# A change to a kernel

A Trainium2 kernel in Tile. Each change is traced through the code before it is run; then its result is given, and at the end why.

## The inputs

From the reference program:

~~~python
D_MODEL = 1024
BATCH = 1
SEQ = 256
DEPTH = 1
N_MEM = 256
EPS = 1e-6
MLSTM_HEADS = 4
MLSTM_HEAD_DIM = D_MODEL // MLSTM_HEADS
MLSTM_DIM = MLSTM_HEADS * MLSTM_HEAD_DIM
MLSTM_CHUNK = 128
CONV_WIDTH = 4
SGU_GROUPS = 8
SGU_GROUP_DIM = D_MODEL // SGU_GROUPS
SGU_DIM = SGU_GROUPS * SGU_GROUP_DIM
SGU_CHUNK = 128
N_BRANCH = 2
IN_WIDTHS = (2 * MLSTM_DIM, MLSTM_DIM, MLSTM_DIM, MLSTM_HEADS, MLSTM_HEADS, SGU_DIM, SGU_DIM, N_BRANCH * D_MODEL)
IN_DIM = sum(IN_WIDTHS)
SPLIT_POINTS = tuple(int(s) for s in np.cumsum(IN_WIDTHS)[:-1])
XATTN_HEADS = 4
XATTN_HEAD_DIM = D_MODEL // XATTN_HEADS
XATTN_DIM = XATTN_HEADS * XATTN_HEAD_DIM
MOE_GROUPS = 4
EXPERTS_PER_GROUP = 8
N_EXPERTS = MOE_GROUPS * EXPERTS_PER_GROUP
MOE_TOPK = 2
EXPERT_FF = D_MODEL // 2
MOE_BLOCK = 128
GRID_W = 64
CTX_LEN = 256
D_HYENA = 512
HYENA_ORDER = 2
FILTER_EMB = 33
FILTER_WIDTH = 64
FILTER_TARGET = 1e-2
FAST_DECAY_PCT = 0.3
SLOW_DECAY_PCT = 1.5
N_HEADS = 4
HEAD_DIM = 64
def setup_inputs(seed=0):
    out = dict(first_inputs(seed))
    for name, value in second_inputs(seed + 1).items():
        if name != "x":
            out[name + "_2"] = value
    return out
def setup_inputs(seed=0):
    import zlib
    import numpy as np
    out = dict(_drawn_inputs(seed))
    spreads = {}
    factors = {'norm_mix_g': 3.42,
     'b_gate': 8.0,
     'conv_b': 48.899,
     'mh_norm_g': 4.691,
     'sgu_norm_g': 5.064,
     'b_s': 4.104,
     'norm_x_g': 7.07,
     'norm_mem_g': 8.0,
     'b_rg': 64.0,
     'b_re': 37.744,
     'norm_f_g': 8.532,
     'b_ada_2': 3.325,
     'g_mix_post_2': 34.407,
     'g_ffn_pre_2': 2.725,
     'g_ffn_post_2': 36.074,
     'hy_conv_b_2': 28.69,
     'hy_f_b1_2': 18.183,
     'hy_f_b2_2': 19.125,
     'hy_f_b3_2': 4.639,
     'hy_f_freq_2': 25.343,
     'lambda_q1_2': 3.177,
     'lambda_k1_2': 170.824,
     'att_subln_g_2': 39.624,
     'norm_moe_g': 8.0,
     'w_rg': 3.051,
     'w_re': 3.004,
     'w1': 2.82,
     'g_mix_pre_2': 2.772,
     'hy_f_w1_2': 3.161,
     'hy_f_w2_2': 2.89,
     'hy_f_w3_2': 3.025,
     'lambda_q2_2': 8.0,
     'lambda_k2_2': 64.0}
    for name, (base, spread) in spreads.items():
        noise = np.random.default_rng([zlib.crc32(name.encode()), seed]).standard_normal(out[name].shape)
        drawn = base * np.exp(spread * noise) if base else spread * noise
        out[name] = __import__('jax').numpy.asarray(drawn.astype(out[name].dtype))
    for name, factor in factors.items():
        out[name] = (out[name] * factor).astype(out[name].dtype)
    return out
~~~

## The kernel

This version passes the check below. Parts that the changes do not touch are left out, as marked.

~~~python
import math
from contextlib import ExitStack
import numpy as np
import concourse.bass as bass
import concourse.tile as tile
from concourse import mybir
F32 = mybir.dt.float32
F32R = mybir.dt.float32r
BF16 = mybir.dt.bfloat16
I32 = mybir.dt.int32
AF = mybir.ActivationFunctionType
OP = mybir.AluOpType
AX = mybir.AxisListType
PSUM = bass.MemoryType.PSUM
P = 128
# ... lines 16 to 81 left out
def body(nc, tc, I, out, dbg=None):
    with ExitStack() as ctx:
        _body(nc, tc, I, out, ctx, dbg or {})
def _body(nc, tc, I, out, ctx, dbg):
    V, A, G, T = nc.vector, nc.scalar, nc.gpsimd, nc.tensor
    traced = []
    cst = ctx.enter_context(tc.tile_pool(name="cst", bufs=1))
    NA = 5
    wpA = ctx.enter_context(tc.tile_pool(name="wpA", bufs=NA))
    wk = ctx.enter_context(tc.tile_pool(name="wk", bufs=1))
# ... lines 92 to 103 left out
        return wk.tile(list(shape), dt, name=name, tag="xT" + g, bufs=2)
# ... lines 105 to 125 left out
    def wload(src, k, n):
        v = wtile(k, n)
        nc.sync.dma_start(v, src.rearrange("(k p) n -> p k n", p=P))
# ... lines 129 to 131 left out
    def bcast(pl, src, n, off=0, eng=None, name=None, **kw):
        t = pl.tile([P, n], F32, name=name or "bc", **kw)
        (eng or nc.gpsimd).dma_start(t, bass.AP(tensor=src.tensor, offset=src.offset + off, ap=[[0, P], [1, n]]))
        return t
    mixctx = ExitStack()
    wk.tile([P, 8], F32, name="home", tag="rs8", bufs=4)
# ... lines 138 to 140 left out
    wk.tile([P, 2, 2], F32, name="home", tag="ss4", bufs=2)
# ... lines 142 to 177 left out
    ident, ones = ca[:, 0:P], ca[:, P:2 * P]
    bif = bcast(cst, I["b_if"], 8, name="bif")
    after, pend, last = [], [], {}
# ... lines 181 to 189 left out
        return wk.tile([P, D], BF16, name="junk", tag="junk", bufs=1)
    def sumsq(src, name="ss"):
        ss = wk.tile([P, 2], F32, name=name, tag="ss", bufs=4)
        for t in range(2):
            A.activation(junk(), src[:, t, :], AF.Square, accum_out=ss[:, t:t + 1])
        return ss
    def hilo(hi, lo, src, sc=1.0):
        A.activation(hi, src, AF.Copy, scale=sc)
        V.scalar_tensor_tensor(lo, src, sc, f(hi), op0=OP.mult, op1=OP.subtract)
    def lo_of(lo, hi, src, g_, b):
        tb = wk.tile([P, S], F32, name="tb", tag="tb", bufs=1)[:, :lo.shape[1]]
        V.tensor_scalar(tb, src, g_, b, op0=OP.mult, op1=OP.add)
# ... lines 202 to 206 left out
    def rows_of(dst, gcol):
        for hf in range(2):
            p = smp("rbc")
            for k in range(4):
                T.matmul(p[:, k * P:(k + 1) * P], gcol[:, 4 * hf + k:4 * hf + k + 1].to_broadcast([P, P]), ident,
                         start=True, stop=True)
            V.tensor_copy(dst[:, hf * 512:(hf + 1) * 512], p)
    def tr4(nat, kk):
        p = tpp()
        for j in range(2):
            for t in range(2):
                T.transpose(p[:, j * S + t * P:j * S + (t + 1) * P], nat[:, t, (kk + j) * P:(kk + j + 1) * P], ident)
        return p.rearrange("p (k s) -> p k s", k=2)
    def tr_split(src, KB, gcol=None, sc=1.0, bcol=None, hl=None, name="t", g="A"):
        hi, lo = hl if hl else (xTt(name + "h", g), xTt(name + "l", g))
        for kk in range(0, KB, 2):
            pv = tr4(src, kk)
            if gcol is None:
                hilo(hi[:, kk:kk + 2, :], lo[:, kk:kk + 2, :], pv, sc)
                continue
            for j in range(2):
                k = kk + j
                if bcol is None:
                    hilo(hi[:, k, :], lo[:, k, :], pv[:, j, :], gcol[:, k:k + 1])
                else:
                    last["hi"] = A.activation(hi[:, k, :], pv[:, j, :], AF.Identity, bias=bcol[:, k:k + 1],
                                              scale=gcol[:, k:k + 1])
                    lo_of(lo[:, k, :], hi[:, k, :], pv[:, j, :], gcol[:, k:k + 1], bcol[:, k:k + 1])
        return hi, lo
    def split(w, n, place=None):
        if place:
            h, l = place()
        else:
            pl, nb = halves[0]
            halves.append(halves.pop(0))
            h = pl.tile([P, 512], F32R, name="wh", tag="wh", bufs=nb)
            l = pl.tile([P, 512], F32R, name="wl", tag="wl", bufs=nb)
        with tc.issue_after(last["sq"].ins) if "sq" in last else ExitStack():
            last["act"] = A.activation(h[:, :n], w, AF.Copy)
        last["dve"] = V.tensor_tensor(l[:, :n], w, f(h[:, :n]), op=OP.subtract)
        return h, l
    def dense(xh, xl, KB, ws, n, consume, ahead=None, tail=0):
        accs = [acc(), acc()]
        def products(k, t, h, l):
            s = slice(t * P, (t + 1) * P)
            p = accs[t][:, :n]
            T.matmul(p, xh[:, k, s], h[:, :n], start=k == 0, stop=False)
            T.matmul(p, xh[:, k, s], l[:, :n], start=False, stop=False)
            traced[:] = [T.matmul(p, xl[:, k, s], h[:, :n], start=False, stop=k == KB - 1)]
        held = []
        for k in range(KB):
            if ahead:
                ahead(k)
            held.append((k, split(ws[k // 4][:, k % 4, :], n)))
            if pend:
                pend.pop(0)()
            if k < KB - tail:
                for t in range(2):
                    products(k, t, *held[-1][1])
                held.pop()
            if k % 4 == 3 and after:
                after.pop(0)()
        for t in range(2):
            for k, hl in held:
                products(k, t, *hl)
            consume(t, accs[t][:, :n])
    def dense_T(xh, xl, KB, ws, n, consume, ahead=None):
        nb = n // P
        accs = [acc().rearrange("p (b s) -> p b s", b=2) for _ in range(0, nb, 2)]
        for k in range(KB):
            if ahead:
                ahead(k)
            h, l = split(ws[k // 4][:, k % 4, :], n)
            if pend:
                pend.pop(0)()
            for b in range(nb):
                s = slice(b * P, (b + 1) * P)
                p = accs[b // 2][:, b % 2, :]
                T.matmul(p, h[:, s], xh[:, k, :], start=k == 0 and b % 2 == 0, stop=False)
                T.matmul(p, h[:, s], xl[:, k, :], start=False, stop=False)
                T.matmul(p, l[:, s], xh[:, k, :], start=False, stop=k == KB - 1 and b in (nb - 1, b // 2 * 2 + 1))
            if k % 4 == 3 and after:
# ... lines 289 to 295 stand in the diff
            for k in range(8):
                sp[-1].append(split(ws[k // 4][:, k % 4, :], n, places[i_]))
# ... lines 298 to 309 stand in the diff
            if done:
                done(t)
    def in_pool(pl, bufs, n):
        def place():
            return [pl.tile([P, 512], F32R, name=nm, tag=nm, bufs=bufs) for nm in ("sh", "sl")]
        return [place] * n
    def tr_t(src, t, hi, lo, gcol, bcol):
        s = slice(t * P, (t + 1) * P)
# ... lines 318 to 324 stand in the diff
                A.activation(hi[:, k, s], pj, AF.Identity, bias=bcol[:, k:k + 1], scale=gcol[:, k:k + 1])
                lo_of(lo[:, k, s], hi[:, k, s], pj, gcol[:, k:k + 1], bcol[:, k:k + 1])
    def copy_to(dst, **kw):
        def c(t, p):
            A.activation(dst[:, t, :], p, AF.Copy, **{k: v[:, t:t + 1] for k, v in kw.items()})
        return c
    class pe_after:
        def __enter__(self):
            self.c = tc.issue_after(traced[-1].ins) if traced else ExitStack()
            return self.c.__enter__()
        def __exit__(self, *a):
            return self.c.__exit__(*a)
    mx = mixctx.enter_context(pool("mx"))
    halves[:] = [(wk, 4)] * 2 + [(mx, 2)]
    mx.tile([P, 16], F32, name="pad")
    def big(name, shape=(P, 2, D)):
        return mx.tile(list(shape), F32, name=name, tag="big", bufs=6)
    xh, xl = xm
    def x_hilo(k):
        hilo(xh[:, k, :], xl[:, k, :], xT0[:, k, :], col["norm_mix_g"][:, k:k + 1])
    for k in range(2):
        x_hilo(k)
    cbm = mx.tile([P, I["c_b"].shape[1]], F32, name="cbm")
    nc.sync.dma_start(cbm, I["c_b"])
    triu, maskT, maskN, sel127, nident = (cbm[:, k * P:(k + 1) * P] for k in range(5))
    rx = rsq(sumsq(x), 2, 1.0 / D, name="rx", pl=mx)
    rxh = mx.tile([P, 2], F32, name="rxh")
    V.tensor_scalar(rxh, rx, 0.5, None, op0=OP.mult)
    adac = cst.tile([P, 48, 2], F32, name="adac")
    mods = cst.tile([P, 7, 8], F32, name="mods")
    bada = col["b_ada_2"]
    def cond(pl, names):
        t = pl.tile([P, len(names), D], F32, name="cb")
        for i_, nm in enumerate(names):
            nc.gpsimd.dma_start(t[:, i_, :], bass.AP(tensor=I[nm].tensor, offset=I[nm].offset, ap=[[0, P], [1, D]]))
        return t
    def ada_steps(cb, n0, n1, k, tile_, ahead):
        w = {}
        ns = list(range(n0, n1, k))
        def load(i_):
            if i_ < len(ns):
                w[i_] = tile_()
                nc.gpsimd.dma_start(w[i_], I["l_waT"][ns[i_] * P:(ns[i_] + k) * P, :].rearrange("(k p) n -> p k n", p=P))
        def first():
            with tc.issue_after(last["act"].ins):
                A.activation(cb, cb, AF.Silu)
            with tc.issue_after(last["pool"].ins):
                for i_ in range(ahead):
                    load(i_)
        def step(i_):
            for b in range(k):
                n = ns[i_] + b
                for r_ in range(cb.shape[1]):
                    with tc.issue_after(last["dve"].ins):
                        V.scalar_tensor_tensor(junk(), w[i_][:, b, :], 1.0, cb[:, r_, :], op0=OP.mult, op1=OP.mult,
                                               accum_out=adac[:, n, r_:r_ + 1])
            load(i_ + ahead)
        return [first] + [lambda i_=i_: step(i_) for i_ in range(len(ns))]
    def make_mods():
        for r_ in range(2):
            V.tensor_tensor(adac[:, 0:16, r_], adac[:, 0:16, r_], bada[:, 0:16], op=OP.add)
            V.scalar_tensor_tensor(mods[:, r_, :], adac[:, 8:16, r_], 1.0, col["g_mix_pre_2"], op0=OP.add, op1=OP.mult)
            V.tensor_copy(mods[:, 5 + r_, :], adac[:, 0:8, r_])
    def make_mods2():
        V.tensor_tensor(adac[:, 16:40, 0], adac[:, 16:40, 0], bada[:, 16:40], op=OP.add)
        V.scalar_tensor_tensor(mods[:, 2, :], adac[:, 32:40, 0], 1.0, col["g_ffn_pre_2"], op0=OP.add, op1=OP.mult)
        V.tensor_tensor(mods[:, 3, :], adac[:, 16:24, 0], col["g_mix_post_2"], op=OP.mult)
    def make_mods3():
        V.tensor_tensor(adac[:, 40:48, 0], adac[:, 40:48, 0], bada[:, 40:48], op=OP.add)
        V.tensor_tensor(mods[:, 4, :], adac[:, 40:48, 0], col["g_ffn_post_2"], op=OP.mult)
    def none():
        pass
    with tc.issue_after(last["pool"].ins):
        cb = cond(mx, ("c_2", "c_ctx_2"))
    steps = ada_steps(cb, 0, 16, 1, lambda: wk.tile([P, 1, D], F32, name="waT", tag="xTB", bufs=2), 2)
    after += [none] * 5 + [steps[0], none]
    for i_ in range(1, 17, 2):
        after += [steps[i_], steps[i_ + 1], none]
    after.append(make_mods)
    cwc, cbc = col["conv_w"], col["conv_b"]
    rxr = mx.tile([P, S], F32, name="rxr")
    def row_of(dst, src):
        p = smp("row")
        for t in range(2):
            T.matmul(p[:, t * P:(t + 1) * P], src[:, t:t + 1].to_broadcast([P, P]), ident, start=True, stop=True)
        V.tensor_copy(dst, p[:, :S])
    def qk_chunk(ch):
# ... lines 412 to 428 left out
        dense_T(xh, xl, 8, wloads(w_in, ch * 512, 512) if ch else w_qk0, 512, c_qk,
# ... lines 430 to 432 left out
    def v_chunk(ch):
# ... lines 434 to 436 left out
        dense(xh, xl, 8, wloads(w_in, 2048 + ch * 512, 512), 512, c_v)
# ... lines 438 to 441 left out
    def gate_logits():
        pz = smp("pz")
        for k in range(8):
            T.matmul(pz[0:16, :S], whl[:, k, :], xh[:, k, :], start=k == 0, stop=False)
            T.matmul(pz[0:8, :S], whl[:, k, 0:8], xl[:, k, :], start=False, stop=k == 7)
# ... lines 447 to 449 left out
        for t in range(2):
            T.transpose(p[:, 16 * t:16 * t + 16], zT[:, t * P:(t + 1) * P], ident[0:16, 0:16])
# ... lines 452 to 471 left out
    sp = mx.tile([P, 2, 4], F32, name="sp")
    V.scalar_tensor_tensor(sp, zf, -1.0, zf, op0=OP.mult, op1=OP.max)
    A.activation(sp, sp, AF.Exp, scale=-1.0)
    A.activation(sp, sp, AF.Ln, bias=1.0)
    lf = mx.tile([P, 2, 4], F32, name="lf")
    V.scalar_tensor_tensor(lf, zf, 0.0, sp, op0=OP.min, op1=OP.subtract)
# ... lines 478 to 484 left out
    for c in range(2):
        pa = smp("pa")
        for h in range(4):
            T.matmul(pa[:, h * P:(h + 1) * P], a_[:, c, h:h + 1].to_broadcast([P, P]), ident, start=True, stop=True)
# ... lines 489 to 508 left out
    ws, iw = ex[:, 0, :], ex[:, 1, :]
# ... lines 510 to 531 left out
    for h in range(4):
        pk = tpp()
        for db in range(2):
            T.transpose(pk[:, db * P:(db + 1) * P], kT[:, 2 * h + db, 0:P], ident)
        kw = mx.tile([P, 256], F32, name="kw", tag="kw", bufs=2)
        V.tensor_scalar(kw, pk[:, :256], ws[:, h:h + 1], 1.0 / 16, op0=OP.mult, op1=OP.mult)
# ... lines 538 to 565 left out
    for base, dst in ((5128, vn), (4104, uu)):
        for ch in range(2):
            def c_g(t, p, ch=ch, dst=dst):
                A.activation(dst[:, t, ch * 512:(ch + 1) * 512], p, AF.Gelu_apprx_tanh, scale=rx[:, t:t + 1])
            dense(xh, xl, 8, wloads(w_in, base + ch * 512, 512), 512, c_g)
# ... lines 571 to 587 left out
    for ch in range(2):
# ... lines 589 to 593 left out
        dense(xh, xl, 8, wloads(w_in, 3072 + ch * 512, 512), 512, c_o)
    for br, dst in ((1, uu), (0, ya)):
        bg = bcast(mx, I["b_gate"], D, off=br * D, tag="gbc", bufs=2)
        for ch in range(2):
# ... lines 598 to 605 left out
            dense(xh, xl, 8, wloads(w_in, 6152 + br * D + ch * 512, 512), 512, c_gt)
# ... lines 607 to 611 left out
    kvctx = ExitStack()
    pp2 = kvctx.enter_context(pool("pp2", "right"))
    kTc, vc = pp2.tile([P, 4, S], F32, name="kTc"), pp2.tile([P, 2, 512], F32, name="vc")
    wbctx = ExitStack()
# ... lines 616 to 618 left out
    xactx = ExitStack()
# ... lines 620 to 650 left out
    for i_, c_ in enumerate((-1.0 / 16, 1.0 / 16)):
        G.tensor_scalar(sc1[:, i_, :], rx1, c_, None, op0=OP.mult)
    xh, xl = tr_split(x, 8, col["norm_x_g"], name="xx", g="B")
# ... lines 654 to 658 left out
    def queries(ch):
        def c_xq(i_, p):
            A.activation(qTx[:, 4 * ch + 2 * i_:4 * ch + 2 * i_ + 2, :], p, AF.Copy)
        dense_T(xh, xl, 8, W["w_xq", ch], 512, c_xq)
    def softmax(ch):
        for h in (2 * ch, 2 * ch + 1):
# ... lines 665 to 674 left out
            for t in range(2):
# ... lines 676 to 681 left out
                for mb in range(2):
                    T.transpose(p2[:, mb * S + t * P:mb * S + (t + 1) * P], pe[:, mb * P:(mb + 1) * P], ident)
# ... lines 684 to 712 left out
    for kk in range(0, 8, 2):
        pv = tr4(cx, kk)
        for j in range(2):
            k = kk + j
# ... lines 717 to 720 left out
    moctx = ExitStack()
# ... lines 722 to 738 left out
    def x_turn(kk):
        pv = tr4(x, kk)
        last["xma"] = A.activation(xmT[:, kk, :], pv[:, 0, :], AF.Copy, scale=g_moe[:, kk:kk + 1])
        last["xm"] = V.tensor_scalar(xmT[:, kk + 1, :], pv[:, 1, :], g_moe[:, kk + 1:kk + 2], None, op0=OP.mult)
# ... lines 743 to 745 left out
    def logits(hf):
        for k in range(4 * hf, 4 * hf + 4):
            for t in range(2):
                traced[:] = [T.matmul(lgp[:, 36 * t:36 * t + 36], xmT[:, k, t * P:(t + 1) * P], wr[:, k, :],
# ... lines 750 to 756 left out
    def ctx_k(n):
        for _ in range(min(n, len(kc_steps))):
            k, b = kc_steps.pop(0)
            traced[:] = [T.matmul(kc[b // 2][:, b % 2 * S:(b % 2 + 1) * S], wck[k // 4][:, k % 4, b * P:(b + 1) * P],
# ... lines 761 to 773 left out
    with pe_after():
# ... lines 775 to 779 left out
    with pe_after():
        for kk in (4, 6):
            x_turn(kk)
# ... lines 783 to 790 left out
    with pe_after():
        ctx_k(2)
    with pe_after():
# ... lines 794 to 800 left out
    def first_max(src, dst, desc, shape, name):
# ... lines 802 to 804 left out
        return m, [
            lambda: V.tensor_reduce(m, src, AX.X, OP.max),
            lambda: V.tensor_tensor(dst, src, m[tuple(ax)].to_broadcast([P] + shape), op=OP.is_equal),
# ... lines 808 to 821 left out
    for u, v in zip(s1, s0):
# ... lines 823 to 833 left out
    with pe_after():
        ctx_k(15)
    p = smp("pp")
    with pe_after():
        T.matmul(p[:, 0:32], striu, ea[:, 0, :], start=True, stop=True)
        T.matmul(p[:, 32:64], striu, ea[:, 1, :], start=True, stop=False)
        traced[:] = [T.matmul(p[:, 32:64], ones, ea[:, 0, :], start=False, stop=True)]
    with pe_after():
        T.matmul(p[:, 64:96], ones, ea[:, 0, :], start=True, stop=False)
        traced[:] = [T.matmul(p[:, 64:96], ones, ea[:, 1, :], start=False, stop=True)]
# ... lines 844 to 858 left out
    def gather(iot, d1, d2, xg, rs):
# ... lines 860 to 864 left out
        def block(k):
            p = (tpp if k % 2 else smp)("pxg")[:, :256]
            for t in range(2):
                for z_ in range(2):
                    traced[:] = [T.matmul(p, xn[z_][:, t, k * P:(k + 1) * P], hot[:, t, :], start=t + z_ == 0, stop=t + z_ == 2)]
            A.activation(xg[:, k, :], p, AF.Copy, scale=col["l_gmoe"][:, k:k + 1])
        def norms():
            p = smp("prs")
            for q in range(2):
                for t in range(2):
                    traced[:] = [T.matmul(p[:, q:q + 1], f(hot[:, t, q * P:(q + 1) * P]), rxm[:, t:t + 1], start=t == 0, stop=t == 1)]
# ... lines 876 to 888 left out
    with pe_after():
        ctx_k(8)
    for st_ in steps:
        with pe_after():
            st_()
    with pe_after():
# ... lines 895 to 901 left out
    def ctx_v(wv, cT):
        pv = [acc("cv") for _ in range(2)]
        for k in range(4):
            for t in range(2):
                traced[:] = [T.matmul(pv[t], cT[:, k, t * P:(t + 1) * P], wv[:, k, :], start=k == 0, stop=k == 3)]
        return pv
    with tc.issue_after(first_hot.ins):
# ... lines 909 to 916 left out
        for k, m in enumerate((m1a, m2a)):
# ... lines 918 to 928 left out
    def bc_rows(dst, src):
        p = smp("prow")
        for k in range(2):
            for t in range(2):
                traced[:] = [T.matmul(p[:, k * S + t * P:k * S + (t + 1) * P], src[:, k, t:t + 1].to_broadcast([P, P]), ident,
                            start=True, stop=True)]
        V.tensor_copy(dst, p.rearrange("p (k s) -> p k s", k=2))
    def combine(rw, sid, po, rs, done=None, parts=False):
# ... lines 937 to 945 left out
        hl = [None, None]
        def cut(hf):
            hl[hf] = [wk.tile([P, 512], F32R, name=n_, tag=g_, bufs=4) for n_, g_ in (("oth", "wh"), ("otl", "wl"))]
            hilo(*hl[hf], po[hf], gs[:, 0:1])
        def add(t, hf):
            p = smp("py") if t == 0 else tpp("py")
            for z_ in range(2):
                traced[:] = [T.matmul(p, ET[:, t * P:(t + 1) * P], hl[hf][z_], start=z_ == 0, stop=z_ == 1)]
            xs = x[:, t, hf * 512:(hf + 1) * 512]
            V.tensor_tensor(xs, p, xs, op=OP.add)
            if done:
                done(t, hf, xs)
# ... lines 958 to 975 left out
    def overflow(n_over):
        with tc.If(n_over > 0):
            octx = ExitStack()
# ... lines 979 to 999 left out
            for k, e in enumerate(Ek):
# ... lines 1001 to 1010 left out
            with tc.For_i(0, n_over, 1):
# ... lines 1012 to 1020 left out
                sgs = [wk.tile([P, 512], F32, name="osg%d" % st, tag="wh", bufs=4) for st in range(2)]
                hps = [[acc("oh%d%d" % (q, st)) for st in range(2)] for q in range(2)]
                for q, nm in enumerate(("w1", "w3")):
# ... lines 1024 to 1028 left out
                ohT = [wk.tile([P, 2, S], F32, name="ohT%d" % q, tag="wh", bufs=4) for q in range(2)]
                for st in range(2):
# ... lines 1031 to 1033 left out
                    for q in range(4):
                        traced[:] = [T.transpose(p[:, q * P:(q + 1) * P], sgs[st][:, q * P:(q + 1) * P], ident)]
# ... lines 1036 to 1055 left out
    pre = ExitStack()
    late = {}
    lam = cst.tile([P, 1], F32, name="lam")
    def lambdas():
# ... lines 1060 to 1065 left out
        traced[:] = [T.matmul(p[:, 0:1], ones[0:1, :], ls[:, 0:1], start=True, stop=True)]
        V.tensor_copy(lam, p[:, 0:1])
    def filters():
# ... lines 1069 to 1073 left out
        wc = late["wc"] = ExitStack()
# ... lines 1075 to 1079 left out
        fctx = late["fctx"] = ExitStack()
# ... lines 1081 to 1104 left out
        def inverse():
            hilo(*dfs, dft)
            for ri in range(2):
                p = tpp()
                for fb_ in range(2):
                    for t in range(2):
                        traced[:] = [T.transpose(p[:, fb_ * S + t * P:fb_ * S + (t + 1) * P], dft[:, ri, t, fb_ * P:(fb_ + 1) * P], ident)]
                A.activation(inv[:, ri], p.rearrange("p (b s) -> p b s", b=2), AF.Copy, scale=(1 - 2 * ri) / 256.0)
        def f1():
            p = smp("f1")
            traced[:] = [T.matmul(p[0:64, :S], w1, zT, start=True, stop=True)]
            h1 = st["h1"] = fp.tile([64, S], F32, name="fh1")
            sin_of(h1, p[0:64, :S], fb[:, 0:1], fb[:, 2:3])
        def f2():
            p = smp("f2")
            traced[:] = [T.matmul(p[0:64, :S], w2, st["h1"], start=True, stop=True)]
# ... lines 1121 to 1123 left out
        def f3(n):
# ... lines 1125 to 1127 left out
            for t in range(2):
                for d_ in range(2):
                    p = smp("f3")
                    traced[:] = [T.matmul(p, st["h2"][:, t * P:(t + 1) * P], w3[:, d_ * 512:(d_ + 1) * 512], start=True, stop=True)]
# ... lines 1132 to 1136 left out
            st["src"] = (sm_, hh[:, 1])
        def fH(n, ri):
            src = st["src"][ri]
            for fb_ in range(2):
                p = smp("fH")
                for t in range(2):
                    traced[:] = [T.matmul(p, dft[:, ri, t, fb_ * P:(fb_ + 1) * P], src[:, t, :], start=t == 0, stop=t == 1 and ri == 1)]
                if ri == 0:
                    for k in range(4):
                        traced[:] = [T.matmul(p[:, k * P:(k + 1) * P], col["hy_bias_2"][:, 4 * n + k:4 * n + k + 1].to_broadcast([P, P]),
                                    ident, start=False, stop=k == 3)]
                A.activation(Hf[:, n, ri, fb_, :], p, AF.Copy)
        for at, g_ in zip(((9, 1), (9, 2), (10, 1), (10, 2), (11, 1), (11, 2), (12, 1), (13, 1)),
# ... lines 1150 to 1168 left out
    def first_load(nm, e, kb, tag):
        src = erows(nm, e, kb * 4, 4)
        if tag == "xg":
            v = mo.tile([P, 4, 512], F32, name="w0", tag="xg", bufs=2)
            ts = [v[:, k, :] for k in range(4)]
            nc.sync.dma_start(v, src)
        else:
            ts = [wk.tile([P, 512], F32, name="w0", tag=tag, bufs=4) for k in range(4)]
            for k in range(4):
                nc.sync.dma_start(ts[k], src[:, k, :])
        early[nm, e, kb] = ts
    def norm_part(t, hf, xs):
# ... lines 1181 to 1187 left out
        for i_, v in enumerate((xs, xr)):
# ... lines 1189 to 1206 left out
    def up(j, nm, hps, kbs):
        s0 = (j % 2) * P
        for kb in kbs:
            we = [eload(nm, 2 * j + e, kb, 4, 512) for e in range(2)]
            for k in range(4):
                for e in range(2):
                    traced[:] = [T.matmul(hps[64 * e:64 * e + 64, :], xgs[j][0][:, 4 * kb + k, s0 + 64 * e:s0 + 64 * e + 64], we[e][k],
# ... lines 1214 to 1220 left out
    def turn(sg):
        p = tpp()
        for q in range(4):
            traced[:] = [T.transpose(p[:, q * P:(q + 1) * P], sg[:, q * P:(q + 1) * P], ident)]
# ... lines 1225 to 1227 left out
    def down(j, hT):
        po = [acc("po0"), acc("po1")]
        for kb in range(2):
            we = [eload("w2", 2 * j + e, kb, 2, 1024) for e in range(2)]
            for q in range(2):
                for hf in range(2):
                    for e in range(2):
                        traced[:] = [T.matmul(po[hf][64 * e:64 * e + 64, :], hT[:, 2 * kb + q, 64 * e:64 * e + 64],
                                    we[e][q][:, hf * 512:(hf + 1) * 512], start=kb + q == 0, stop=kb + q == 2)]
        return po
    def down_last(j, hT, done):
# ... lines 1239 to 1245 left out
        give = combine(rows[:, 0], slotc[:, j:j + 1], po, norm_of(j), done, parts=True)
        for hf, k0 in ((0, 0), (0, 2), (1, 0), (1, 2)):
            with pe_after():
                for k in range(k0, k0 + 2):
                    for e in range(2):
                        traced[:] = [T.matmul(po[hf][64 * e:64 * e + 64, :], hT[:, k, 64 * e:64 * e + 64],
                                    we[k // 2][e][:, k % 2, hf * 512:(hf + 1) * 512], start=k == 0, stop=k == 3)]
            if hf:
                with pe_after():
# ... lines 1255 to 1259 left out
    def after_down(j, po, done=None):
        with pe_after():
            combine(rows[:, 0], slotc[:, j:j + 1], po, norm_of(j), done)
    for j in range(NJ):
        if j == JO:
            with pe_after():
# ... lines 1266 to 1268 left out
            traced.clear()
            overflow(n_over)
            traced.clear()
# ... lines 1272 to 1276 left out
        with pe_after():
# ... lines 1278 to 1282 left out
        if hT is not None:
            with pe_after():
                po = down(j - 1, hT)
        if (j, 1) in hooks:
            with pe_after():
                hooks[j, 1]()
        h3 = acc("hw3")
        with pe_after():
            up(j, "w3", h3, (0, 1))
        V.tensor_tensor(by_row(sg, 4), by_row(sg, 4), in_block(h3, 4), op=OP.mult)
        if j == 0:
            lambdas()
            n_over = nc.values_load(novi[0:1, 0:1], min_val=0, max_val=7)
            with pe_after():
# ... lines 1297 to 1300 left out
        with pe_after():
            gather_some(4)
        if j == 4:
            wv = ctx_v_load(0)
            with pe_after():
                for t, p in enumerate(ctx_v(wv, cxT[:, 0:4, :])):
                    A.activation(vc[:, t, :], p, AF.Copy)
        if (j, 2) in hooks:
            with pe_after():
                hooks[j, 2]()
        with pe_after():
# ... lines 1312 to 1314 left out
    with pe_after():
# ... lines 1316 to 1332 left out
    xh, xl = tr_split(xs2, 8, mods[:, 0, :], bcol=mods[:, 5, :], name="x2", g="B")
# ... lines 1334 to 1342 left out
    hyctx = ExitStack()
# ... lines 1344 to 1349 left out
    steps = ada_steps(cb2, 16, 40, 1, lambda: hy.tile([P, 1, D], F32, name="waT", tag="waT", bufs=2), 2)
# ... lines 1351 to 1353 left out
    for ch in range(3):
# ... lines 1355 to 1361 left out
        dense_T(xh, xl, 8, wloads(w_in2, ch * 512, 512), 512, c_h)
# ... lines 1363 to 1365 left out
    for n in range(2):
        znh, znl = u4("znh", F32R), u4("znl", F32R)
        for t in range(2):
            p = tpp()
            for b in range(4):
                T.transpose(p[:, b * P:(b + 1) * P], zt[:, b, t * P:(t + 1) * P], ident)
# ... lines 1372 to 1390 left out
        for b2 in range(2):
            p = smp("iy")
            for j in range(2):
                b = 2 * b2 + j
                for q, yy in enumerate((Yr, Yi)):
# ... lines 1396 to 1408 left out
    for ch in range(2):
        nat = hy.tile([P, 2, 512], F32, name="qk2", tag="nat", bufs=1)
        dense(xh, xl, 8, wloads(w_in2, 1536 + ch * 512, 512), 512, copy_to(nat))
# ... lines 1412 to 1422 left out
        for kk in (0, 2):
            p = tr4(nat, kk)
            A.activation((qT2, kTn)[ch][:, kk:kk + 2, :], p, AF.Copy)
    aT6 = hy.tile([P, 6, 4, P], F32, name="aT6", tag="parts", bufs=1)
    aTs = [aT6[:, i_] for i_ in range(6)] + [hy.tile([P, 4, P], F32, name="aT%d" % i_) for i_ in range(2)]
    def softmaxes(t, h):
# ... lines 1429 to 1431 left out
        for j, kk in enumerate((kTn, kTc)):
            for i_ in range(2):
                r = slice(64 * i_, 64 * i_ + 64)
                T.matmul(ps_[i_][:, j * S:(j + 1) * S], qT2[r, h, t * P:(t + 1) * P], kk[r, h, :], start=True, stop=True)
# ... lines 1436 to 1444 left out
        for mb in range(4):
            T.transpose(p[:, mb * P:(mb + 1) * P], pe[:, 0, mb * P:(mb + 1) * P], ident)
        A.activation(aTs[4 * t + h], p.rearrange("p (m s) -> p m s", m=4), AF.Copy)
    for t in range(2):
        for h in range(4):
            softmaxes(t, h)
        if after:
            after.pop(0)()
    dense(xh, xl, 8, wloads(w_in2, 2560, 512), 512, copy_to(vn2))
    gts = [xTt("gts%d" % br, "A", F32) for br in range(2)]
    def gate(br, ch):
        def c_g2(i_, p):
            A.activation(gts[br][:, 4 * ch + 2 * i_:4 * ch + 2 * i_ + 2, :], p, AF.Tanh, scale=0.5)
        dense_T(xh, xl, 8, wloads(w_in2, 3072 + br * D + ch * 512, 512), 512, c_g2)
    gate(0, 0)
    oo = u4("oo")
    for t in range(2):
        po = acc("pao")
        for h in range(4):
            for mb in range(4):
                T.matmul(po[:, h * P:(h + 1) * P], aTs[4 * t + h][:, mb, :], (vn2, vc)[mb // 2][:, mb % 2, h * P:(h + 1) * P],
                         start=mb == 0, stop=mb == 3)
        V.tensor_scalar(oo[:, t, :], po, -2.0 ** 65, 2.0 ** 65, op0=OP.max, op1=OP.min)
        for h in range(4):
            A.activation(junk()[:, :P], oo[:, t, h * P:(h + 1) * P], AF.Square, scale=2.0 ** -40,
                         accum_out=os_[:, 4 * t + h:4 * t + h + 1])
    V.tensor_scalar(om, os_, 2.0 ** 48, None, op0=OP.is_lt)
    V.tensor_scalar(os_, os_, 2.0 ** 48 - 2.0 ** 24, None, op0=OP.min)
    r = rsq(os_, 8, 2.0 ** 73)
    V.tensor_tensor(r, r, om, op=OP.mult)
    for t in range(2):
        for h in range(4):
            o_ = oo[:, t, h * P:(h + 1) * P]
            V.tensor_scalar(o_, o_, r[:, 4 * t + h:4 * t + h + 1], None, op0=OP.mult)
    sub4 = hy.tile([P, 4], F32, name="sub4")
    V.tensor_scalar(sub4, col["att_subln_g_2"].to_broadcast([P, 4]), 1.0 - 0.2, None, op0=OP.mult)
    gate(0, 1)
    oh, ol = tr_split(oo, 4, sub4, hl=(u4("o2h", F32R, (P, 4, S)), u4("o2l", F32R, (P, 4, S))))
    gate(1, 0)
    gate(1, 1)
    mh2, ml2 = xTt("mx2h", "B"), xTt("mx2l", "B")
    for br, (bh, bl, wn) in enumerate(((z2h, z2l, "w_hy_up_2"), (oh, ol, "w_att_up_2"))):
        for ch in range(2):
            def c_up2(i_, p, ch=ch, br=br):
                s = slice(4 * ch + 2 * i_, 4 * ch + 2 * i_ + 2)
                g0, g_ = gts[0][:, s, :], gts[br][:, s, :]
                V.scalar_tensor_tensor(g_, g_, 1.0, p, op0=OP.add, op1=OP.mult)
                if br:
                    V.tensor_tensor(g_, g0, g_, op=OP.add)
                    hilo(mh2[:, s, :], ml2[:, s, :], g_, 0.5)
            dense_T(bh, bl, 4, wloads(I[wn][0], ch * 512, 512, KB=4), 512, c_up2)
    while after:
        after.pop(0)()
    hyctx.close()
    halves[:] = [(wk, 4)]
    pre.close()
    kvctx.close()
    set_ring([wpA] * NA)
    t2ctx = ExitStack()
    tp2 = t2ctx.enter_context(pool("t2"))
    def post(gcol):
        gb = tp2.tile([P, D], F32, name="gb", tag="bc", bufs=1)
        spread(gb, gcol)
        ys = [tp2.tile([P, D], F32, name="py", tag="py", bufs=2) for t in range(2)]
        ss = wk.tile([P, 2, 2], F32, name="ss4", tag="ss4", bufs=2)
        def use(ch):
            def c_p(t, p):
                A.activation(junk()[:, :512], p, AF.Square, accum_out=ss[:, t, ch:ch + 1])
                s = slice(ch * 512, (ch + 1) * 512)
                V.tensor_tensor(ys[t][:, s], p, gb[:, s], op=OP.mult)
            return c_p
        def add(t, n=D):
            s2 = wk.tile([P, 1], F32, name="s2", tag="ss", bufs=4)
            V.tensor_tensor(s2, ss[:, t, 0:1], ss[:, t, 1:2], op=OP.add)
            r = rsq(s2, 1, 1.0 / D)
            for s in (slice(c, c + n) for c in range(0, D, n)):
                V.scalar_tensor_tensor(x[:, t, s], ys[t][:, s], r, x[:, t, s], op0=OP.mult, op1=OP.add)
                yield s
        return use, add, ys
    use, add, ys = post(mods[:, 3, :])
    xh, xl = xTt("xfh", "A"), xTt("xfl", "A")
    def ffn_in(t):
        list(add(t))
        ss = wk.tile([P, 1], F32, name="ssf", tag="ss", bufs=4)
# ... lines 1529 to 1539 stand in the diff
    cb3 = cond(ff, ("c_2",))
    after += [none] * 3
    for st_ in ada_steps(cb3, 40, 48, 1, lambda: ff.tile([P, 1, D], F32, name="waT", tag="waT", bufs=1), 1):
        after += [st_, none]
    after.append(make_mods3)
    NK = DFF // P
    fh = ff.tile([P, NK, S], F32R, name="fh")
    fl = ff.tile([P, NK, S], F32R, name="fl")
    for c0 in range(0, DFF, 512):
        n = min(512, DFF - c0)
        sgt = ff.tile([P, 2, 512], F32, name="sgt", tag="sgt", bufs=2)
        def c_sg(t, p, sgt=sgt):
            A.activation(sgt[:, t, :p.shape[1]], p, AF.Silu)
        def c_up(t, p, sgt=sgt):
# ... lines 1554 to 1560 stand in the diff
            continue
        sT = sgt.rearrange("p t (b s) -> p (t b) s", b=2)
        def c_sgT(i_, p):
            A.activation(sT[:, 2 * i_:2 * i_ + 2, :], p, AF.Silu)
        def c_upT(i_, p):
            u = sT[:, 2 * i_:2 * i_ + 2, :]
            k = c0 // P + 2 * i_
            V.tensor_tensor(u, p, u, op=OP.mult)
            hilo(fh[:, k:k + 2, :], fl[:, k:k + 2, :], u)
        dense_T(xh, xl, 8, wg, n, c_sgT)
        dense_T(xh, xl, 8, wu, n, c_upT)
    while after:
        after.pop(0)()
    use, add, ys = post(mods[:, 4, :])
    for ch in range(2):
        dense(fh, fl, NK, wloads(I["w_ffn_down_2"][0], ch * 512, 512, KB=NK), 512, use(ch), tail=4 * ch)
    for t in range(2):
        for s in add(t, 512):
            nc.sync.dma_start(out[0, t * P:(t + 1) * P, s], x[:, t, s])
    t2ctx.close()
_INS = ["x", "mem", "norm_mix_g", "w_in", "b_gate", "b_if", "conv_w", "conv_b", "mh_norm_g", "sgu_norm_g", "w_s", "b_s",
        "w_out", "norm_x_g", "norm_mem_g", "w_xq", "w_xkv", "w_xo", "norm_moe_g", "w_rg", "b_rg", "w_re", "b_re", "w1",
        "w3", "w2", "norm_f_g", "c_2", "ctx_2", "c_ctx_2", "w_ada_2", "b_ada_2", "g_mix_pre_2", "g_mix_post_2",
        "g_ffn_pre_2", "g_ffn_post_2", "w_in_2", "hy_conv_w_2", "hy_conv_b_2", "hy_f_w1_2", "hy_f_b1_2", "hy_f_w2_2",
        "hy_f_b2_2", "hy_f_w3_2", "hy_f_b3_2", "hy_f_freq_2", "hy_bias_2", "lambda_q1_2", "lambda_k1_2", "lambda_q2_2",
        "lambda_k2_2", "att_subln_g_2", "w_hy_up_2", "w_att_up_2", "w_out_2", "w_ffn_gate_2", "w_ffn_up_2",
        "w_ffn_down_2"]
def kernel(**inputs):
    import concourse.bacc as _bacc
    from concourse.bass_utils import run_bass_kernel_spmd as _run
    nc = _bacc.Bacc("TRN2", target_bir_lowering=False, num_devices=1, dynamic_dma_scratch_size=8192)
    arrays, args = {}, {}
    for name, a in layout({n: inputs[n] for n in _INS}).items():
        arrays[f"in_{name}_dram"] = a
        args[name] = nc.dram_tensor(f"in_{name}_dram", a.shape, mybir.dt.from_np(a.dtype), kind="ExternalInput").ap()
    out = nc.dram_tensor("out_0_dram", (1, S, D), F32, kind="ExternalOutput").ap()
    with tile.TileContext(nc) as tc:
        body(nc, tc, args, out)
    r = _run(nc, [arrays], core_ids=[0])
    return r.results[0]["out_0_dram"]
~~~

## The check

Each version is built for the chip and then run in the instruction-level simulator with its race detector on. The run must end, and the outputs must be finite and agree with the reference within bounds. A version can fail by a data race, a semaphore race, a deadlock, NaN or inf, wrong values, a read of memory that it has not written, or a refusal by the build. The simulator fills memory that was never written with NaN and refuses most reads of bytes that still belong to an earlier tile. Tile gives a tile its slot at its first write; tiles of one tag take their slots in the order in which the code first writes them, while other ready work may be reordered; a deadlock over slots is found when the kernel is built.

## Change 1, to the kernel above

~~~diff
--- before.py
+++ after.py
@@ -289,7 +289,7 @@
                 after.pop(0)()
         for i, p in enumerate(accs):
             consume(i, p[:, :min(2, nb - 2 * i), :])
-    def dense_tm(xh, xl, chunks, places, done=None):
+    def dense_tm(xh, xl, chunks, places, done=None, amid=None):
         sp, i_ = [], 0
         for ws, n, _ in chunks:
             sp.append([])
@@ -298,12 +298,16 @@
                 i_ += 1
         for t in range(2):
             s = slice(t * P, (t + 1) * P)
-            for (ws, n, consume), hl in zip(chunks, sp):
+            for ci, ((ws, n, consume), hl) in enumerate(zip(chunks, sp)):
                 p = acc()[:, :n]
                 for k, (h, l) in enumerate(hl):
-                    T.matmul(p, xh[:, k, s], h[:, :n], start=k == 0, stop=False)
-                    T.matmul(p, xh[:, k, s], l[:, :n], start=False, stop=False)
-                    T.matmul(p, xl[:, k, s], h[:, :n], start=False, stop=k == 7)
+                    if (ci, k) == (len(chunks) - 1, 4) and amid and t in amid:
+                        with pe_after():
+                            amid[t]()
+                    with pe_after():
+                        T.matmul(p, xh[:, k, s], h[:, :n], start=k == 0, stop=False)
+                        T.matmul(p, xh[:, k, s], l[:, :n], start=False, stop=False)
+                        traced[:] = [T.matmul(p, xl[:, k, s], h[:, :n], start=False, stop=k == 7)]
                     if k % 4 == 3 and after:
                         after.pop(0)()
                 consume(t, p)
@@ -318,7 +322,7 @@
         for kk in (0, 4):
             p = tpp()
             for j in range(4):
-                T.transpose(p[:, j * P:(j + 1) * P], src[:, (kk + j) * P:(kk + j + 1) * P], ident)
+                traced[:] = [T.transpose(p[:, j * P:(j + 1) * P], src[:, (kk + j) * P:(kk + j + 1) * P], ident)]
             for j in range(4):
                 k = kk + j
                 pj = p[:, j * P:(j + 1) * P]
@@ -1529,11 +1533,12 @@
         A.activation(junk(), x[:, t, :], AF.Square, accum_out=ss)
         r = rsq(ss, 1, 1.0 / D)
         V.tensor_scalar(ys[t], x[:, t, :], r, None, op0=OP.mult)
+    def ffn_turn(t):
         tr_t(ys[t], t, xh, xl, mods[:, 2, :], adac[:, 24:32, 0])
     spctx = ExitStack()
     sp = spctx.enter_context(pool("sp"))
     dense_tm(mh2, ml2, [(wloads(I["w_out_2"][0], ch * 512, 512), 512, use(ch)) for ch in range(2)],
-             [None] * 4 + in_pool(sp, 12, 12), done=ffn_in)
+             [None] * 4 + in_pool(sp, 12, 12), done=ffn_in, amid={1: lambda: ffn_turn(0)})
     tap("x4", x)
     spctx.close()
     ff = t2ctx.enter_context(pool("ff"))
@@ -1554,7 +1559,8 @@
             V.tensor_tensor(sgt[:, t, :p.shape[1]], p, sgt[:, t, :p.shape[1]], op=OP.mult)
         wg, wu = wloads(I["w_ffn_gate_2"][0], c0, n), wloads(I["w_ffn_up_2"][0], c0, n)
         if c0 == 0:
-            dense_tm(xh, xl, [(wg, n, c_sg), (wu, n, c_up)], [None] * 4 + in_pool(ff, 10, 10) + [None] * 2)
+            dense_tm(xh, xl, [(wg, n, c_sg), (wu, n, c_up)], [None] * 4 + in_pool(ff, 10, 10) + [None] * 2,
+                     amid={0: lambda: ffn_turn(1)})
             for kk in range(0, n // P, 2):
                 k = c0 // P + kk
                 hilo(fh[:, k:k + 2, :], fl[:, k:k + 2, :], tr4(sgt, kk))
~~~

### Trace

1. The diff, in order.
- Hunk 1: `dense_tm` gains `amid=None`; no buffer is touched.
- Hunk 2: on the last chunk at k=4, `amid[t]()` may run. Each group of three matmuls goes inside `pe_after()`, and `traced` takes the third. PSUM from `acc()`; operands are the split tiles `h`, `l`.
- Hunk 3: `tr_t` records its transposes in `traced`; PSUM from `tpp()`.
- Hunk 4: `tr_t` leaves `ffn_in` for the new `ffn_turn(t)`. The `w_out_2` call passes `amid={1: ... ffn_turn(0)}`. Buffers: `ys`, `xh`/`xl` (tag xTA).
- Hunk 5: the gate/up call passes `amid={0: ... ffn_turn(1)}`.

2. Names and first writers. `ffn_turn` reads `ys[t]`, written by `V.tensor_scalar(ys[t], ...)` in `ffn_in(t)`. In the first call, `done(0)` is traced after both chunks of t=0. `ffn_turn(0)` comes at t=1, ci=1, k=4, which is later. `done(1)` is traced at the end of that call, and `ffn_turn(1)` comes inside the next call. `ys` is rebound only at `use, add, ys = post(mods[:, 4, :])`, after both. Every read therefore has its write before it in the trace.

3. Are the columns of `xh`, `xl` written before the gate/up matmuls read them? At t=0 the slice is 0:128, written by `ffn_turn(0)` in the earlier call. At t=1 it is 128:256, written by `ffn_turn(1)` at t=0, ci=1, k=4. The parameters `xh`, `xl` in the first call are `mh2`, `ml2`, so the closure's `xh`, `xl` are separate tiles. Tile tracks these read-after-write edges, and this suspicion closes.

4. Does inserting transposes in the middle of an open accumulation group break its sum? The group writes a tile from `acc()`; the transposes write one from `tpp()`. Two live PSUM tiles never share a bank. The Trainium skill's PSUM page says a start flag clears bits only in the bank it writes, on the quadrants written. The open group keeps its bits.

5. What do the new order edges do? `pe_after` opens `tc.issue_after(traced[-1].ins)`, and each instruction traced in the block on that engine gets an edge to it. After each k, `traced[:]` holds the third matmul. So group (t, ci, k) follows the preceding group, and the chain runs t=0 ci=0 k=0..7, t=0 ci=1 k=0..7, t=1 ci=0 k=0..7, t=1 ci=1 k=0..7. At k=4 of the last chunk the transposes sit inside the chain. Before the change, ready matmuls could be reordered across these groups; now TensorE must take them in the code's order. The question is whether any operand needs a later group first.

6. First call, `w_out_2`. The splits are all traced before any matmul: `sp[-1].append(split(..., places[i_]))` over two chunks of 8 gives 16. The places are `[None] * 4 + in_pool(sp, 12, 12)`. A `None` place takes `halves[0]`. `halves[:] = [(wk, 4)]` is set after `hyctx.close()`, so the tags `wh` and `wl` have 4 slots. Splits 0..3 take these 4, and splits 4..15 take the 12 slots of `sp`. That is 16 live pairs in 16 slots, so no split waits on a later matmul of this call. `ffn_turn(0)` needs only t=0 results, and its group stands at t=1. No cycle here.

7. Second call, gate/up. The places are `[None] * 4 + in_pool(ff, 10, 10) + [None] * 2`, again 16. Running i_:
- i_=0..3 (ci=0, k=0..3): `wk` slots 1..4 of `wh`/`wl`.
- i_=4..13 (ci=0 k=4..7 and ci=1 k=0..5): the 10 slots in `ff`.
- i_=14, 15 (ci=1, k=6, 7): `wk` again, fifth and sixth tiles of a four-slot tag.
Could another entry in `halves` hold the last two? Lines 1529 to 1539 all stand in the diff and none sets `halves`; nor does the printed text between `halves[:] = [(wk, 4)]` and this call. The count is six tiles on four slots.

8. Who frees a slot for split 14? The first tile is that of split 0. Its readers are the matmuls at ci=0, k=0 for both t=0 and t=1, because `hl` is read on every pass of `for t in range(2)`. A tile's release depends on all its accessors, so split 14 cannot be written until the t=1, ci=0, k=0 matmuls have been done. Split 15 likewise needs t=1, ci=0, k=1.

9. Who reads split 14? The group t=0, ci=1, k=6. Under the earlier code, with no order edge, t=1 ci=0 k=0 and k=1 could go ahead of t=0 ci=1 k=6. They need splits 0 and 1, `xh` columns 128:256 and an accumulator, none of which depends on split 14. That is how four slots served six tiles.

10. The same with the new edges:
- t=0 ci=1 k=6 reads split 14.
- split 14 waits for a `wh` slot, released after t=1 ci=0 k=0.
- t=1 ci=0 k=0 is traced in `pe_after`, with its edge on the third matmul of t=0 ci=1 k=7.
- that one is chained behind k=6.
This closes a cycle. Does anything traced between break the chain? `after.pop(0)()` runs ada steps, which trace DMAs, a Silu and VectorE work and never touch `traced`. `consume` is `c_sg` or `c_up`, with no TensorE instruction visible. The edge from t=1 ci=0 k=0 to t=0 ci=1 k=7 therefore stands.

11. Could the slots come free another way? Splits 0..3 are the four tiles ahead of 14 in the tag, and each is read again at t=1 (k=0..3 of ci=0). Any of the four needs a t=1 matmul. No alternative release exists, on any schedule.

12. Remaining place: `spctx.close()` before `ffn_turn(1)`. That call uses `ys`, `xh`/`xl`, `tb` and `tpp`, none in `sp`. This closes.

13. Weighing. The data paths of the moved transpose hold. The cycle of steps 8 to 10 is fixed by the order edges and slot counts, so it is certain, and a deadlock over slots is met when the kernel is built. The forecast is a deadlock in the gate/up `dense_tm`.

Verdict before the run: it deadlocks (chance of passing: 4 in 100).

### Result

The version deadlocked.

~~~text
DeadlockException: Deadlock detected!
Tile wh_9425 (needed by I-9427, InstActivation from kernel.py::245) is waiting for a slot of tag 'wh' (without tag= or offset=, a tile's tag is its name) of pool 'wk' (bufs=4); all of that tag's slots are held by wh_9369, wh_9373, wh_9377, wh_9381.
Tile waT_9557 (needed by I-9558, InstDMACopy from kernel.py::371) is waiting for a slot of tag 'waT' (without tag= or offset=, a tile's tag is its name) of pool 'ff' (bufs=1); all of that tag's slots are held by waT_9527.
Tile w_9890 (needed by I-9891, InstDMACopy from kernel.py::128) is waiting for a slot of tag 'w' (without tag= or offset=, a tile's tag is its name) of pool 'wpA' (bufs=5); all of that tag's slots are held by w_9367, w_9605, w_9607, w_9609, w_9611.
If the tiles on a line above must be live at the same time, raise bufs= for their tag or give some of them another tag.
  line 1603, in kernel: with tile.TileContext(nc) as tc:
~~~

## Trying a fix

Step 10 found it: wh_9425 is split 14, and wh_9369 to wh_9381 are splits 0 to 3, held for t=1 matmuls that are chained behind its reader. The waT and w lines are further waits. Ending the chain after the last turned t reopens the path without taking space.

~~~diff
--- before.py
+++ after.py
@@ -305,5 +305,5 @@
                         with pe_after():
                             amid[t]()
-                    with pe_after():
+                    with pe_after() if amid and t <= max(amid) else ExitStack():
                         T.matmul(p, xh[:, k, s], h[:, :n], start=k == 0, stop=False)
                         T.matmul(p, xh[:, k, s], l[:, :n], start=False, stop=False)
~~~

In the gate/up call only t=0 stays chained. `ffn_turn(1)` needs no split past the twelfth, so the t=1, ci=0 matmuls at k=0 and k=1 can run and free slots for splits 14 and 15. The `w_out_2` call keeps its whole chain and has 16 slots. No buffer is added. The remaining risk is a wait in left-out lines, since `ffn_turn(1)` is now traced behind the waiting splits. Chance of passing: 86 in 100.

The patched version passed the check.

The run confirms that ending the chain at `max(amid)` lets the build place every slot; the patched version was not run on a chip. It cures the fault: `ffn_turn(1)` stays amid the gate/up call, and so does its t=0 chain. Given up are the order edges on the t=1 groups there, and on every group of any call without `amid`, of which none is printed. No other printed call needs mending, since `w_out_2` has a place for all 16 splits. The wait feared in left-out lines did not show.

## Why change 1 failed

The rule that decides the case is Tile's: a tile gets its slot at its first write, and only after all accessors of the slot's old tile. A split written late in a tag must therefore not have its own reader ordered before the last reader of the tile that it replaces. Before the change no edge did so: TensorE was free to take ready t=1 groups while the t=0 group waited for its split.

On a chip. The build stops while the instructions are being ordered, so no program exists and nothing reaches a chip.

The trace in hindsight. The forecast was right. Steps 7 to 10 decided it, and they hold. The result settles step 7's doubt about `halves`: pool `wk` is the one named, so no other entry supplied a slot. Step 6 left the `w_out_2` call free of a cycle; the patched version keeps the chain there and passes. Step 10 relied on the ada steps not touching `traced`, which the printed `ada_steps` confirms.

To carry over. When a change fixes the order of instructions that were free to be reordered, count the tiles of each tag that are live along the new order against `bufs`, and check that no tile waits for a slot whose last reader is now ordered behind that tile's own reader.
